# A change to a kernel

A Trainium2 kernel in Tile for eight cores. Each change is traced through the code before it is run; then its result is given, and at the end why.

## The inputs

From the reference program:

~~~python
D_MODEL = 1024
BATCH = 1
SEQ = 512
DEPTH = 1
N_MEM = 256
GRID_W = 64
HY_W = 512
NA_HEADS = 8
NA_HEAD_DIM = 64
NA_W = NA_HEADS * NA_HEAD_DIM
NA_WIN_ROWS = 8
NA_WIN_COLS = 16
SC_W = 512
XA_HEADS = 4
XA_HEAD_DIM = D_MODEL // XA_HEADS
D_FF = 2816
HY_ORDER = 2
HY_EMB = 33
HY_HIDDEN = 64
HY_FAST_DECAY = 0.3
HY_SLOW_DECAY = 1.5
HY_TARGET = 1e-2
N_BRANCH = 3
EPS = 1e-6
PROJ_W = 3 * HY_W + 3 * NA_W + 3 * SC_W + N_BRANCH * D_MODEL
kernel_name = "hybrid_hyena_natten_shortconv_encoder"
_drawn_inputs = setup_float32
def setup_float32(seed: int = 0) -> dict:
    key = jax.random.key(0)
    ks = jax.random.split(key, 24)
    def nrm(k, shape, scale):
        return jax.random.normal(k, shape, jnp.float32) * scale
    return {
        "x": nrm(ks[0], (BATCH, SEQ, D_MODEL), 1.0),
        "mem": nrm(ks[1], (BATCH, N_MEM, D_MODEL), 1.0),
        "norm_gains": 1.0 + nrm(ks[2], (DEPTH, 6, D_MODEL), 0.05),
        "mem_norm": 1.0 + nrm(ks[3], (DEPTH, D_MODEL), 0.05),
        "w_in": nrm(ks[4], (DEPTH, D_MODEL, PROJ_W), D_MODEL ** -0.5),
        "gate_bias": nrm(ks[5], (DEPTH, N_BRANCH, D_MODEL), 0.02),
        "hy_short_w": nrm(ks[6], (DEPTH, 3, 3 * HY_W), 3 ** -0.5),
        "hy_w1": nrm(ks[7], (DEPTH, HY_EMB, HY_HIDDEN), HY_EMB ** -0.5),
        "hy_b1": nrm(ks[8], (DEPTH, HY_HIDDEN), 0.02),
        "hy_w2": nrm(ks[9], (DEPTH, HY_HIDDEN, HY_HIDDEN), HY_HIDDEN ** -0.5),
        "hy_b2": nrm(ks[10], (DEPTH, HY_HIDDEN), 0.02),
        "hy_w3": nrm(ks[11], (DEPTH, HY_HIDDEN, 2 * HY_ORDER * HY_W), 0.05 * HY_HIDDEN ** -0.5),
        "hy_freq": 1.0 + nrm(ks[12], (DEPTH, 2, HY_HIDDEN), 0.05),
        "hy_bias": nrm(ks[13], (DEPTH, HY_ORDER, HY_W), 0.1),
        "na_rpb": nrm(ks[14], (DEPTH, NA_HEADS, 2 * NA_WIN_ROWS - 1, 2 * NA_WIN_COLS - 1), 0.02),
        "sc_conv_w": nrm(ks[15], (DEPTH, 3, SC_W), 3 ** -0.5),
        "w_branch": nrm(ks[16], (DEPTH, N_BRANCH, HY_W, D_MODEL), HY_W ** -0.5),
        "w_out": nrm(ks[17], (DEPTH, D_MODEL, D_MODEL), D_MODEL ** -0.5),
        "xa_wq": nrm(ks[18], (DEPTH, D_MODEL, D_MODEL), D_MODEL ** -0.5),
        "xa_wkv": nrm(ks[19], (DEPTH, D_MODEL, 2 * D_MODEL), D_MODEL ** -0.5),
        "xa_wo": nrm(ks[20], (DEPTH, D_MODEL, D_MODEL), D_MODEL ** -0.5),
        "ffn_up": nrm(ks[21], (DEPTH, D_MODEL, 2 * D_FF), D_MODEL ** -0.5),
        "ffn_conv": nrm(ks[22], (DEPTH, 3, 2 * D_FF), 3 ** -0.5),
        "ffn_down": nrm(ks[23], (DEPTH, D_FF, D_MODEL), D_FF ** -0.5),
    }
def setup_float32(seed=0):
    import zlib
    import numpy as np
    out = dict(_drawn_inputs(seed))
    spreads = {}
    factors = {'gate_bias': 8.0, 'hy_b1': 8.0, 'hy_b2': 8.0, 'hy_freq': 8.0, 'na_rpb': 26.761}
    for name, (base, spread) in spreads.items():
        noise = np.random.default_rng([zlib.crc32(name.encode()), seed]).standard_normal(out[name].shape)
        drawn = base * np.exp(spread * noise) if base else spread * noise
        out[name] = __import__('jax').numpy.asarray(drawn.astype(out[name].dtype))
    for name, factor in factors.items():
        out[name] = (out[name] * factor).astype(out[name].dtype)
    return out
def setup_inputs():
    return {k: jnp.asarray(v).astype(jnp.bfloat16) for k, v in setup_float32(0).items()}
~~~

## The kernel

This version passes the check below. Parts that the changes do not touch are left out, as marked.

~~~python
import math
import ml_dtypes
import numpy as np
import concourse.bass as bass
from concourse import mybir
BF = mybir.dt.bfloat16
F32 = mybir.dt.float32
ALU = mybir.AluOpType
ACT = mybir.ActivationFunctionType
AX = mybir.AxisListType
G = [list(range(8))]
EPS = 1e-6
MAGIC = 12582912.0
ALL = ("core_a", "core_b", "hbm")
PAIR = ("core_a", "core_b")
W0 = (0, 8, 24, 32)
def input_shard_spec():
    return {
        "hy_bias": (None, None, ALL),
        "na_rpb": (None, ALL, None, None),
        "sc_conv_w": (None, None, ALL),
        "mem": (None, "hbm", None),
        "xa_wq": (None, None, PAIR),
        "xa_wo": (None, PAIR, None),
        "ffn_down": (None, ALL, None),
    }
def _consts():
    i = np.arange(512)
    ang = np.pi * np.outer(2 * i + 1, 2 * i + 1) / 2048.0
    dft = np.cos(ang).reshape(4, 128, 512).transpose(1, 0, 2)
    dft = np.ascontiguousarray(dft.reshape(128, 2048)).astype(ml_dtypes.bfloat16)
    w = np.pi * (2 * i + 1) / 1024.0
    cw = (np.cos(w / 2) / 512).reshape(4, 128).T
    sw = (np.sin(w / 2) / 512).reshape(4, 128).T
    fcst = np.ascontiguousarray(np.concatenate([cw, sw, -cw, 1.0 - 2.0 * (np.arange(128)[:, None] % 2)], 1)).astype(np.float32)
    f32 = np.float32
    t = np.linspace(0.0, 1.0, 512, dtype=f32)[:, None]
    ww = (2.0 * math.pi * np.arange(512, dtype=f32)[:, None] / 512).astype(f32)
    f = np.linspace(1e-4, 15, 16, dtype=f32)[None, :]
    z = np.concatenate([t, np.cos(f * ww), -np.sin(f * ww)], -1).astype(f32)
    zh = z.astype(ml_dtypes.bfloat16)
    zl = (z - zh.astype(f32)).astype(ml_dtypes.bfloat16)
    z66 = np.ascontiguousarray(np.concatenate([zh.T, zl.T], 1))
    deltas = np.abs(np.linspace(math.log(1e-2) / 1.5, math.log(1e-2) / 0.3, 512, dtype=f32))
    dec = np.exp(-t * deltas[None, :]).astype(f32)
    dec = np.ascontiguousarray(dec.reshape(4, 128, 8, 64).transpose(2, 1, 0, 3).reshape(8, 128, 256))
    ident = np.eye(128, dtype=f32)
    masks = np.zeros((3, 8, 16, 8, 32), f32)
    for n, ti in enumerate((0, 1, 3)):
        c = 16 * ti + np.arange(16)
        cs = np.clip(c - 8, 0, 48)
        kc = W0[ti] + np.arange(32)
        ok = (kc[None] >= cs[:, None]) & (kc[None] < cs[:, None] + 16)
        masks[n] = np.where(ok, 0.0, -1e30)[None, :, None, :]
    masks = masks.reshape(3, 128, 256)[:, ::-1].transpose(1, 0, 2).reshape(128, 768)
    cpk = np.ascontiguousarray(np.concatenate([ident, masks, ident[::-1]], 1)).astype(ml_dtypes.bfloat16)
    return dft, fcst, z66, dec, cpk
def kernel(tc, ins, outs):
    nc = tc.nc
    V, S, T, P, SY = nc.vector, nc.scalar, nc.tensor, nc.gpsimd, nc.sync
    dft_d, fc_d, z_d, dec_d, cpk_d = _consts()
    dft_d = nc.inline_tensor(dft_d, name="c_dft")
    fc_d = nc.inline_tensor(fc_d, name="c_fc")
    z_d = nc.inline_tensor(z_d, name="c_z")
    dec_d = nc.inline_tensor(dec_d, name="c_dec")
    cpk_d = nc.inline_tensor(cpk_d, name="c_pk")
    scr2 = nc.dram_tensor("rpb_win", [3, 16, 480], BF)
    scr = nc.dram_tensor("rpb_pad", [15, 64], BF)
    ds = bass.ds
    from contextlib import ExitStack
    with ExitStack() as es:
        main_pool = es.enter_context(tc.sbuf_pool(name="sb", bufs=1))
        wk2 = es.enter_context(tc.sbuf_pool(name="wk", bufs=2))
        es2 = ExitStack()
        pp = [
# ... lines 76 to 79 left out
        def sb(shape, dt=BF, name=None):
            return cur[0].tile(shape, dt, name=name)
        def msb(shape, dt=BF, name=None):
            return main_pool.tile(shape, dt, name=name)
        def mm():
            return pp[0].tile([128, 512], F32, name="mm")
        def tp():
            return pp[1].tile([128, 1024], BF, name="tp")
# ... lines 88 to 96 left out
        dft = msb([128, 2, 4, 512], name="dft")
        hT = msb([128, 8, 512], name="hT")
        w_in = ins["w_in"][0].rearrange("(k p) n -> p k n", p=128)
        def load_w(name, cols, width, off):
            w = wtiles.get(name)
            if w is None:
                w = sb([128, 8, len(cols) * width], name=name)
            for n, c in enumerate(cols):
                SY.dma_start(out=w[:, :, n * width : (n + 1) * width], in_=w_in[:, :, ds(off + c, width)])
            return w
        zt = sb([33, 2, 512], name="zt")
        SY.dma_start(out=zt[:], in_=z_d[:, :].rearrange("p (a t) -> p a t", a=2))
        w1s = sb([33, 64], name="w1s")
        SY.dma_start(out=w1s[:], in_=ins["hy_w1"][0])
        ident_t = msb([128, 128], name="ident_t")
        SY.dma_start(out=ident_t[:], in_=cpk_d[:, 0:128])
        ident = ident_t[:]
        warmt = msb([128, 512], name="warmt")
# ... lines 115 to 118 left out
        P.dma_start(out=prf[2:4], in_=ins["hy_freq"][0].unsqueeze(1).to_broadcast([2, 2, 64]))
# ... lines 120 to 122 left out
        for hf in range(2):
# ... lines 124 to 126 left out
        P.dma_start(out=pad[:, 16:47], in_=ins["na_rpb"][0, 0])
        w2f = sb([128, 128], F32, name="w2f")
# ... lines 129 to 133 left out
        mhalf = msb([128, 1], F32, name="mhalf")
        V.memset(mhalf[:], -0.5)
        pid = SY.partition_id()
        o64 = pid * 64
        wT0 = load_w("wT0", (0, 512), 64, o64)
        SY.dma_start(out=prow[0:48, :], in_=ins["norm_gains"][0].rearrange("a (k p) -> (a k) p", p=128))
        hs = ins["hy_short_w"][0].rearrange("a (g c) -> a g c", g=3)
        SY.dma_start(out=prow[48:51, :].rearrange("a (g c) -> a g c", g=2), in_=hs[:, 0:2, ds(o64, 64)])
        SY.dma_start(out=prow[51:54, 0:64], in_=hs[:, 2, ds(o64, 64)])
        SY.dma_start(out=dft[:, 0], in_=dft_d[:, :].rearrange("p (k f) -> p k f", k=4))
        fcst = sb([128, 13], F32, name="fcst")
        SY.dma_start(out=fcst[:], in_=fc_d[:, :])
        wT1 = load_w("wT1", (1536, 2048), 64, o64)
        w3 = sb([128, 4, 64], name="w3")
        for hf in range(2):
            SY.dma_start(
                out=w3[64 * hf : 64 * hf + 64], in_=ins["hy_w3"][0].rearrange("p (g c) -> p g c", g=4)[:, :, ds(o64, 64)]
            )
        dec = sb([128, 4, 64], F32, name="dec")
        SY.dma_start(out=dec[:], in_=dec_d[ds(pid, 1), :, :].rearrange("o p (t c) -> p (o t) c", t=4))
        brow = sb([1, 128], name="brow")
        SY.dma_start(out=brow[:], in_=ins["hy_bias"][:, :, :].rearrange("o a c -> o (a c)"))
        SY.dma_start(out=scr[:, :], in_=pad[:])
        wnv = load_w("wnv", (2560,), 64, o64)
        prow3 = msb([14, 128], name="prow3")
        P.memset(prow3[:], 0)
        prow2 = msb([18, 128], name="prow2")
        P.memset(prow2[:], 0)
        P.dma_start(out=prow3[0:8, :], in_=ins["mem_norm"][0].rearrange("(k p) -> k p", p=128))
        gb = ins["gate_bias"][0].rearrange("a n -> (a n)")
        SY.dma_start(out=prow3[8:11, :], in_=gb[ds(pid * 384, 384)].rearrange("(a p) -> a p", a=3))
        P.dma_start(out=prow3[11:14, 0:64], in_=ins["sc_conv_w"][0])
        wT3 = load_w("wT3", (1024, 3072), 64, o64)
        nb = sb([128, 3, 256], name="nb")
# ... lines 168 to 170 left out
        cpk = sb([128, 896], name="cpk")
        SY.dma_start(out=cpk[:], in_=cpk_d[:, 128:1024])
# ... lines 173 to 175 left out
        mem = sb([128, 1024], name="mem")
        SY.dma_start(out=mem[:], in_=ins["mem"][0])
        hd2 = nc.s_assert_within(pid >> 1, 0, 3) * 256
        wkv = ins["xa_wkv"][0].rearrange("(k p) n -> p k n", p=128)
        SY.dma_start(out=wk[:], in_=wkv[:, :, ds(hd2, 256)])
        SY.dma_start(out=wq[:], in_=ins["xa_wq"][0].rearrange("(k p) n -> p k n", p=128))
        wG = load_w("wG", (0,), 384, pid * 384 + 4608)
        wb = msb([128, 3, 4, 1024], name="wb")
        for b in range(3):
            SY.dma_start(out=wb[:, b], in_=ins["w_branch"][0, b].rearrange("(a p) n -> p a n", p=128))
        wv = sb([128, 8, 256], name="wv_sb")
        SY.dma_start(out=wv[:], in_=wkv[:, :, ds(hd2 + 1024, 256)])
        xres = msb([128, 512], name="xres")
        for c in range(2):
            SY.dma_start(
                out=xres[64 * c : 64 * c + 64, :], in_=ins["x"][0, ds(o64, 64), 512 * c : 512 * c + 512]
            )
        grow = msb([128, 3, 512], name="grow")
        for c in range(2):
            SY.dma_start(
                out=grow[64 * c : 64 * c + 64],
                in_=ins["norm_gains"][0, 1:6:2, 512 * c : 512 * c + 512].unsqueeze(0).to_broadcast([64, 3, 512]),
            )
        fcv = ins["ffn_conv"][0].rearrange("a (g c) -> a g c", g=2)
        for a in range(3):
            SY.dma_start(
                out=prow2[4 * a : 4 * a + 4, :],
                in_=fcv[a, :, ds(pid * 352, 256)].rearrange("g (j c) -> g j c", j=2),
            )
            SY.dma_start(out=prow2[12 + 2 * a : 14 + 2 * a, 0:96], in_=fcv[a, :, ds(pid * 352 + 256, 96)])
        wout = msb([128, 8, 1024], name="wout")
        wor = ins["w_out"][0].rearrange("(a p) n -> p a n", p=128)
        SY.dma_start(out=wout[:, 0:2], in_=wor[:, 0:2])
        mo = es.enter_context(tc.manual_schedule(engines={T.engine}))
        em = ExitStack()
        em.enter_context(tc.manual_schedule(engines={V.engine, S.engine}))
        def warm(n):
            p_ = mm()
            for _ in range(n):
                T.matmul(p_[:], warmt[:, 0:128], warmt[:], start=True, stop=True)
        warm(6)
        def params_mm(src, n):
            t_ = mm()
            T.matmul(t_[:, 0:n], src, ident[0:n, 0:n], start=True, stop=True)
            return t_
        def params_ev(t_, n):
            g_ = msb([128, n], F32, name="gc%d" % n)
            V.tensor_copy(g_[:], t_[:, 0:n])
            return g_
        def params(src, n):
            return params_ev(params_mm(src, n), n)
        def sin_arg(p_, col):
            y = wk2.tile([128, 256], F32, name="fy")
            V.tensor_scalar(y[:], p_[:, 0:256], fq[:, col : col + 1], bq[:, col : col + 1], op0=ALU.mult, op1=ALU.add)
            n_ = wk2.tile([128, 256], F32, name="fn")
            V.tensor_scalar(n_[:], y[:], MAGIC, MAGIC, op0=ALU.add, op1=ALU.subtract)
            V.tensor_tensor(y[:], y[:], n_[:], op=ALU.subtract)
            return y[:]
        def sin_layer(p_, col, dst):
            return S.activation(dst[:], sin_arg(p_, col), ACT.Sin, scale=6.283185)
        p2 = mm()
        for hf in range(2):
            for a in range(2):
                T.matmul(
                    p2[64 * hf : 64 * hf + 64, 0:256], w1s[:], zt[:, a, 256 * hf : 256 * hf + 256],
                    start=(a == 0), stop=(a == 1),
                )
        warm(6)
        xn = x_sb
        xss = sb([128, 5], F32, name="xss")
        xrs = sb([128, 4], F32, name="xrs")
        def x_sq(t):
            c = slice(t, t + 1)
            junk = wk2.tile([128, 1024], BF, name="junk")
            if t == 3:
# ... lines 251 to 262 left out
        def x_sqrt(t):
            c = slice(t, t + 1)
            S.activation(xrs[:, c], xss[:, c], ACT.Sqrt, scale=1.0 / 1024, bias=epst[:])
        def x_scale(t):
            c = slice(t, t + 1)
            V.reciprocal(xrs[:, c], xrs[:, c])
            V.tensor_scalar(xn[:, t, :], x_sb[:, t, :], xrs[:, c], None, op0=ALU.mult)
        hbank = [tp() for _ in range(4)]
        def x_tr(t):
            for k in range(8):
                o = (k % 2) * 512 + t * 128
                T.transpose(hbank[k // 2][:, o : o + 128], xn[:, t, k * 128 : k * 128 + 128], ident)
# ... lines 275 to 297 left out
        def gain(n):
            return gc[:, 8 * n : 8 * n + 8]
        fq = sb([128, 2], F32, name="fq")
        V.tensor_scalar(fq[:], pf[:, 2:4], 1.0 / (2 * math.pi), None, op0=ALU.mult)
        bq = sb([128, 2], F32, name="bq")
        V.tensor_tensor(bq[:], pf[:, 0:2], fq[:], op=ALU.mult)
        for hf in range(2):
            q = slice(64 * hf, 64 * hf + 64)
            P.tensor_copy(w2f[q, q], w2b[q, :])
        warm(2)
        h1 = sb([128, 256], F32, name="h1")
        y1 = sin_arg(p2, 0)
        for k in (2, 3, 0, 6, 1, 4, 5, 7):
            src = hbank[k // 2][:, (k % 2) * 512 : (k % 2) * 512 + 512]
            if k in (2, 3, 6, 7):
                S.activation(hT[:, k, :], src, ACT.Copy, scale=gc[:, k : k + 1])
                if k == 6:
                    S.activation(h1[:], y1, ACT.Sin, scale=6.283185)
            else:
                V.tensor_scalar(hT[:, k, :], src, gc[:, k : k + 1], None, op0=ALU.mult)
# ... lines 318 to 324 left out
        gsend = sb([128, 8, 3, 64], name="gsend")
        def ysl(p0, p1, b):
            return ysend[p0:p1, :, b, :]
        def proj(w, c0, c1):
            p_ = mm()
            ks = (2, 3, 0, 6, 1, 4, 7, 5)
            for k in ks:
                T.matmul(p_[0 : c1 - c0, :], w[:, k, c0:c1], hT[:, k, :], start=(k == ks[0]), stop=(k == ks[-1]))
            return p_
        def conv3(dst, src, taps, m):
            S.activation(dst[0:m, :], src[0:m, :], ACT.Copy, scale=taps[1])
            V.scalar_tensor_tensor(dst[0:m, 1:512], src[0:m, 0:511], taps[0], dst[0:m, 1:512], op0=ALU.mult, op1=ALU.add)
            V.scalar_tensor_tensor(dst[0:m, 0:511], src[0:m, 1:512], taps[2], dst[0:m, 0:511], op0=ALU.mult, op1=ALU.add)
        c0 = sb([128, 514], name="c0")
        V.memset(c0[:, 0:514:513], 0)
        for k in range(3):
            P.tensor_scalar(dft[:, 1, k, :], dft[:, 0, k, ::-1], fcst[:, 12:13], None, op0=ALU.mult)
        pT0 = mm()
        ks = (2, 3, 0, 6, 1, 4, 7, 5)
        p2 = mm()
        for k in ks:
            T.matmul(pT0[:], wT0[:, k, :], hT[:, k, :], start=(k == ks[0]), stop=(k == ks[-1]))
            if k == ks[-2]:
                T.matmul(p2[:, 0:256], w2f[:], h1[:], start=True, stop=True)
        h2 = sb([128, 256], BF, name="h2")
        last_sin = sin_layer(p2, 1, h2)
        V.tensor_scalar(dft[:, 1, 3, :], dft[:, 0, 3, ::-1], fcst[:, 12:13], None, op0=ALU.mult)
        pT1 = proj(wT1, 0, 128)
        gc3 = params(prow3[:], 14)
        gbh = msb([128, 3], F32, name="gbh")
        P.tensor_scalar(gbh[:], gc3[:, 8:11], 0.5, None, op0=ALU.mult)
        S.activation(c0[:, 1:513], pT0[:], ACT.Copy)
        S.preload_act_table(ACT.Exp)
        hd = sb([128, 4, 4, 64], F32, name="hd")
        for t2 in range(2):
            p_ = mm()
            q = slice(64 * t2, 64 * t2 + 64)
            for tt in range(2):
                T.matmul(
                    p_[:, tt * 256 : tt * 256 + 256], h2[q, tt * 128 : tt * 128 + 128],
                    w3[q].rearrange("p g c -> p (g c)"), start=True, stop=True,
                )
            for tt in range(2):
                t = 2 * t2 + tt
                V.tensor_tensor(
                    hd[:, t],
                    p_[:, tt * 256 : tt * 256 + 256].rearrange("p (g c) -> p g c", g=4),
                    dec[:, t, :].unsqueeze(1).to_broadcast([128, 4, 64]),
                    op=ALU.mult,
                )
        hdv = hd[:].rearrange("p t (d o) c -> p t d (o c)", d=2)
        V.memset(hdv[0:1, 0, 1, :], 0)
        V.tensor_tensor(hdv[0:1, 0, 0, :], hdv[0:1, 0, 0, :], brow[:], op=ALU.add)
        hpm = sb([128, 4, 2, 128], name="hpm")
        V.tensor_tensor(hpm[:, :, 0, :], hdv[:, :, 0, :], hdv[:, :, 1, :], op=ALU.add)
        V.tensor_tensor(hpm[:, :, 1, :], hdv[:, :, 0, :], hdv[:, :, 1, :], op=ALU.subtract)
        qT = sb([64, 512], name="qT")
        kT = sb([64, 512], name="kT")
        S.activation(
            qT[:].rearrange("p (i r c) -> p i r c", i=4, r=8),
            pT1[0:64, :].rearrange("p (r i c) -> p i r c", r=8, i=4),
            ACT.Copy,
            scale=0.125,
        )
        S.activation(kT[:], pT1[64:128, :], ACT.Copy)
        pv0 = mm()
        for t in range(4):
# ... lines 392 to 409 left out
        for i in range(4):
# ... lines 411 to 413 left out
            )
        kre = sb([128, 2, 4, 64], F32, name="kre")
        kim = sb([128, 2, 4, 64], F32, name="kim")
        for ft in range(4):
            p_ = mm()
            for cs in range(2):
                for k in range(4):
                    T.matmul(
                        p_[:, cs * 256 : cs * 256 + 256],
                        dft[:, cs, k, ft * 128 : ft * 128 + 128],
                        hpm[:, k].rearrange("p a c -> p (a c)"),
                        start=(k == 0),
                        stop=(k == 3),
                    )
            pv = p_[:].rearrange("p (s h o c) -> p s h o c", s=2, h=2, o=2)
            ka = wk2.tile([128, 2, 2, 64], F32, name="ka")
            S.activation(ka[:, 0], pv[:, 0, 0], ACT.Copy, scale=fcst[:, ft : ft + 1])
            S.activation(ka[:, 1], pv[:, 1, 1], ACT.Copy, scale=fcst[:, 8 + ft : 9 + ft])
            V.scalar_tensor_tensor(kre[:, :, ft], pv[:, 1, 0], fcst[:, 4 + ft : 5 + ft], ka[:, 0], op0=ALU.mult, op1=ALU.add)
            V.scalar_tensor_tensor(kim[:, :, ft], pv[:, 0, 1], fcst[:, 4 + ft : 5 + ft], ka[:, 1], op0=ALU.mult, op1=ALU.add)
        def spectrum(rhs, o, yri):
            zz = [mm(), mm()]
            for cs in range(2):
                for ft in range(4):
                    for k in range(4):
                        T.matmul(
                            zz[cs][:, ft * 64 : ft * 64 + 64],
                            dft[:, cs, k, ft * 128 : ft * 128 + 128],
                            rhs(k),
                            start=(k == 0),
                            stop=(k == 3),
                        )
            kr = kre[:, o].rearrange("p f c -> p (f c)")
            ki = kim[:, o].rearrange("p f c -> p (f c)")
            za = wk2.tile([128, 2, 256], BF, name="za")
            zb = wk2.tile([128, 2, 256], BF, name="zb")
            V.tensor_tensor(za[:, 0], zz[0][:, 0:256], kr, op=ALU.mult)
            V.tensor_tensor(zb[:, 1], zz[0][:, 0:256], ki, op=ALU.mult)
            V.tensor_tensor(zb[:, 0], zz[1][:, 0:256], ki, op=ALU.mult)
            V.tensor_tensor(yri[:, 0], za[:, 0], zb[:, 0], op=ALU.add)
            V.tensor_tensor(za[:, 1], zz[1][:, 0:256], kr, op=ALU.mult)
            V.tensor_tensor(yri[:, 1], za[:, 1], zb[:, 1], op=ALU.subtract)
        yri = sb([128, 2, 256], name="yri")
        spectrum(lambda k: vx[:, k, 0:64], 0, yri)
        nbm = sb([128, 3, 256], name="nbm")
        P.tensor_tensor(nbm[:], nb[:], cpk[:, 0:768].rearrange("p (a b) -> p a b", a=3), op=ALU.add)
        k3 = kT[:].rearrange("p (r c) -> p r c", r=8)
        pr = sb([128, 4, 256], name="pr")
# ... lines 462 to 484 left out
        for t in range(4):
            n_ = 0
            for cs in range(2):
                for ft in range(4):
# ... lines 489 to 494 left out
                    )
                    n_ += 1
        z2 = sb([128, 4, 64], name="z2")
        V.tensor_tensor(z2[:], zp[:, 0:256].rearrange("p (t c) -> p t c", t=4), vx[:, :, 64:128], op=ALU.mult)
        V.reciprocal(prc[:], psm[:])
        for i in range(4):
            V.tensor_scalar(pr[:, i, :], pr[:, i, :], prc[:, i : i + 1], None, op0=ALU.mult)
        x2c = sb([64, 512], name="x2c")
        conv3(x2c, pT3, [gc[0:64, 51 + a : 52 + a] for a in range(3)], 64)
        mss = sb([128, 1], F32, name="mss")
        junk = wk2.tile([128, 1024], BF, name="junk")
        S.activation(junk[:], mem[:], ACT.Square, accum_out=mss[:])
        V.tensor_scalar(mss[:], mss[:], 1.0 / 1024, EPS, op0=ALU.mult, op1=ALU.add)
        P.tensor_tensor(mss[:], mss[:], mhalf[:], op=ALU.pow)
        V.tensor_scalar(mem[:], mem[:], mss[:], None, op0=ALU.mult)
        bg = sb([64, 512], name="bg")
        S.activation(bg[:], pT3[64:128, :], ACT.Copy)
        pT2 = proj(wT2, 0, 128)
        yri2 = sb([128, 2, 256], name="yri2")
# ... lines 514 to 527 left out
        def gate(b):
            pg = proj(wG, 128 * b, 128 * b + 128)
            return lambda: S.activation(
                gsend[:, :, b, :], pg[:].rearrange("p (s r) -> p s r", s=8), ACT.Tanh, bias=gbh[:, b : b + 1], scale=0.5
            )
# ... lines 533 to 556 left out
        py = mm()
        n_ = 0
        for cs in range(2):
# ... lines 560 to 566 left out
        for hf in range(2):
# ... lines 568 to 575 left out
        SY.dma_start(out=wo[:], in_=ins["xa_wo"][0].rearrange("(k p) n -> p k n", p=128))
        def exchange2(dsts, srcs, **kw):
            with tc.collective(replica_groups=G, shared_outs=dsts, sems=len(dsts)) as cc:
                incs = [cc.remote_dma_broadcast_einops(d, x, remote_sem=r, **kw) for d, x, r in zip(dsts, srcs, cc.sems)]
                for d, r, inc in zip(dsts, cc.sems, incs):
                    cc.wait_inc(r, inc, acquire=[d])
        def exchange(dst, src, stream=None, **kw):
            with tc.collective(replica_groups=G, shared_outs=[dst], sems=1, stream=stream) as cc:
                (r,) = cc.sems
                inc = cc.remote_dma_broadcast_einops(dst, src, remote_sem=r, **kw)
                cc.wait_inc(r, inc, acquire=[dst])
# ... lines 587 to 589 left out
        for k in range(8):
            T.transpose(t_[:, k * 128 : k * 128 + 128], mem[:, k * 128 : k * 128 + 128], ident)
        V.tensor_tensor(
            memT[:, 0:4, :], t_[:, 0:512].rearrange("p (k m) -> p k m", k=4),
            gc3[:, 0:4].unsqueeze(2).to_broadcast([128, 4, 128]), op=ALU.mult,
        )
        for k in range(4, 8):
            S.activation(memT[:, k, :], t_[:, k * 128 : k * 128 + 128], ACT.Copy, scale=gc3[:, k : k + 1])
        gate(2)()
        V.tensor_copy(wout[0:1, 2, 0:1], gsend[0:1, 0, 2, 0:1])
        SY.dma_start(out=wout[:, 2:8], in_=wor[:, 2:8])
        yrecv = msb([128, 8, 3, 64], name="yrecv")
        grecv = msb([128, 8, 3, 64], name="grecv")
        yr_ = yrecv[:].rearrange("p s b r -> p s (b r)")
        gr_ = grecv[:].rearrange("p s b r -> p s (b r)")
        a2a = "R p S f -> S p R f"
        with tc.collective(replica_groups=G, shared_outs=[yr_, gr_], sems=2) as cc:
            r0, r1 = cc.sems
            i0 = cc.remote_dma_broadcast_einops(yr_, ysend[:].rearrange("p s b r -> p s (b r)"), remote_sem=r0, rearrange=a2a)
            i1 = cc.remote_dma_broadcast_einops(gr_, gsend[:].rearrange("p s b r -> p s (b r)"), remote_sem=r1, rearrange=a2a)
            cc.wait_inc(r0, i0, acquire=[yr_])
            cc.wait_inc(r1, i1, acquire=[gr_])
# ... lines 612 to 625 left out
        p_ = mm()
# ... lines 627 to 682 left out
        def halves_mm(terms):
            p_ = mm()
            n = len(terms)
            for i, (lhs, rhs) in enumerate(terms):
                for c in range(2):
                    T.matmul(p_[64 * c : 64 * c + 64, :], lhs, rhs(c), start=(i == 0), stop=(i == n - 1))
            return p_
        def rstd(ss, bias, name):
            p_ = mm()
            n = len(ss)
            for i, a in enumerate(ss):
                T.matmul(p_[:, 0:1], pairm[:], a, start=(i == 0), stop=(i == n - 1))
            rs = msb([128, 1], F32, name=name)
            rstd.last = S.activation(rs[:], p_[:, 0:1], ACT.Sqrt, scale=1.0 / 1024, bias=bias[:])
            V.reciprocal(rs[:], rs[:])
            return rs
        wk3 = [wk2]
        def sumsq(src, name):
            ss = msb([128, 1], F32, name=name)
            junk = wk3[0].tile([128, 512], BF, name="junk3")
            S.activation(junk[:], src, ACT.Square, accum_out=ss[:])
            return ss[:]
        def norm_residual(p_, bias, g, res, name, mid=None):
# ... lines 706 to 714 left out
            def fin():
                V.scalar_tensor_tensor(of[:], og[:], rs[:], res, op0=ALU.mult, op1=ALU.add)
# ... lines 717 to 722 left out
        def u_out(c):
            S.activation(usend[:, :, c, :], pu[c][:].rearrange("p (q n) -> p q n", q=2), ACT.Copy)
# ... lines 725 to 727 left out
        xT1 = msb([128, 4, 2, 64], name="xT1")
# ... lines 729 to 745 left out
        es2.close()
        pp[0] = es.enter_context(tc.psum_pool(name="ps2", bufs=7, reuse_waits="tile"))
        pp[1] = es.enter_context(tc.psum_pool(name="tpp2", bufs=1, reuse_waits="tile"))
        cur[0] = es.enter_context(tc.sbuf_pool(name="late", bufs=1, reuse_waits="tile"))
        wk3[0] = es.enter_context(tc.sbuf_pool(name="wk3", bufs=2, reuse_waits="tile"))
        rs2 = rstd([ss2], epst, "rs2")
        with tc.issue_after(rstd.last.ins):
            S.preload_act_table(ACT.Exp)
        nm2 = sb([128, 2], F32, name="nm2")
        px = sb([128, 2, 256], name="px")
        pxs = sb([128, 2], F32, name="pxs")
        pxT = sb([128, 4, 128], name="pxT")
        scs = [mm(), mm()]
        for q in range(2):
# ... lines 760 to 769 left out
        for h in range(2):
            V.tensor_reduce(nm2[:, h : h + 1], scs[h][:, 0:256], axis=AX.X, op=ALU.max, negate=True)
            V.tensor_scalar(nm2[:, h : h + 1], nm2[:, h : h + 1], rs2[:], None, op0=ALU.mult)
            lasta = S.activation(
                px[:, h, :], scs[h][:, 0:256], ACT.Exp, bias=nm2[:, h : h + 1], scale=rs2[:], accum_out=pxs[:, h : h + 1]
            )
            V.reciprocal(pxs[:, h : h + 1], pxs[:, h : h + 1])
            V.tensor_scalar(px[:, h, :], px[:, h, :], pxs[:, h : h + 1], None, op0=ALU.mult)
            warm(4)
            for mt in range(2):
                T.transpose(t_[:, (2 * h + mt) * 128 : (2 * h + mt + 1) * 128], px[:, h, mt * 128 : mt * 128 + 128], ident)
            V.tensor_copy(pxT[:, 2 * h : 2 * h + 2], t_[:, h * 256 : h * 256 + 256].rearrange("p (a c) -> p a c", a=2))
        with tc.issue_after(lasta.ins):
            S.preload_act_table(ACT.Sqrt)
        wup = sb([128, 8, 2, 352], name="wup")
        V.tensor_copy(wup[0:1, 0, :, 0], pxT[0:1, 2, 0:2])
        ffu = ins["ffn_up"][0].rearrange("(k p) (g n) -> p k g n", p=128, g=2)
        for g in range(2):
            SY.dma_start(out=wup[:, :, g, :], in_=ffu[:, :, g, ds(pid * 352, 352)])
        wdn = sb([128, 3, 1024], name="wdn")
        V.tensor_copy(wdn[0:1, 0:2, 0], pxT[0:1, 2, 0:2])
        V.tensor_copy(wdn[0:1, 2, 0:2], pxT[0:1, 2, 0:2])
        for j, m in ((0, 128), (1, 128), (2, 96)):
            SY.dma_start(out=wdn[0:m, j, :], in_=ins["ffn_down"][0, 128 * j : 128 * j + m, :])
        pX = mm()
        for q in range(2):
            for n, (h, mt) in enumerate([(h, mt) for h in (0, 2, 1, 3) for mt in range(2)]):
                for c in range(2):
                    T.matmul(
                        pX[64 * c : 64 * c + 64, 256 * q : 256 * q + 256],
                        pxT[:, 2 * (h % 2) + mt, 64 * (h // 2) : 64 * (h // 2) + 64],
                        u_all[q][:, 2 * h + mt, 256 * c : 256 * c + 256],
                        start=(q == 0 and n == 0), stop=(q == 1 and n == 7),
# ... lines 803 to 834 left out
        JM = ((0, 128), (1, 128), (2, 96))
        ups = [(j, m, g, mm()) for j, m in JM for g in range(2)]
        def up_part(t, q):
            j, m, g, p_ = t
            for jj in range(2):
                for c in range(2):
                    T.matmul(
                        p_[0:m, :], wup[:, c * 4 + 2 * q + jj, g, 128 * j : 128 * j + m], halls[q][:, :, jj, c, :],
                        start=(q == 0 and jj == 0 and c == 0), stop=(q == 1 and jj == 1 and c == 1),
                    )
        for t in ups[:2]:
            up_part(t, 0)
        for i, t in enumerate(ups):
# ... lines 848 to 851 left out
            cv = wk3[0].tile([128, 512], BF, name="cv%d" % g)
            cols = [(4 * a + 2 * g + j) if j < 2 else (12 + 2 * a + g) for a in range(3)]
            conv3(cv, p_, [gf[0:m, c : c + 1] for c in cols], m)
            if g == 0:
                ge = wk3[0].tile([128, 512], BF, name="ge")
# ... lines 857 to 888 left out
        def down_out(q):
            per = 512 // pieces[q][1]
            for b in range(8 // per):
                src = pds[q][b][:].rearrange("p (s f) -> p s f", s=per)
                if b % 2:
                    V.tensor_copy(dsends[q][:, per * b : per * b + per, :], src)
                else:
                    S.activation(dsends[q][:, per * b : per * b + per, :], src, ACT.Copy)
# ... lines 897 to 912 left out
        for q, (n0, nw) in enumerate(pieces):
# ... lines 914 to 917 left out
            junk = wk3[0].tile([128, 512], BF, name="junk3")
# ... lines 919 to 938 left out
~~~

## The check

Each version is built for the chip and then run in the instruction-level simulator with its race detector on. The run must end, and the outputs must be finite and agree with the reference within bounds. A version can fail by a data race, a semaphore race, a deadlock, NaN or inf, wrong values, a read of memory that it has not written, or a refusal by the build. The simulator fills memory that was never written with NaN and refuses most reads of bytes that still belong to an earlier tile. Tile gives a tile its slot at its first write; tiles of one tag take their slots in the order in which the code first writes them, while other ready work may be reordered; a deadlock over slots is found when the kernel is built. The race detector takes semaphore waits and drains, with what follows from them, as order. Queue order serves between TensorE's matmuls and transposes, except in the row-tile case below; on another engine it does not order a compute instruction's write after an earlier compute instruction's read, whatever the distance. It also counts as data races, when nothing orders them, two engines on one PSUM bank and 32-partition quadrant, reads included; two matmuls from different row tiles of one tiling mode into one bank and quadrant; and two Pool instructions in which different Q7 cores both read or both write the same 16 partitions, the cores being counted from each operand's start partition. A wait on an engine's compute instruction covers its earlier compute instructions. Most reads of SBUF or PSUM bytes last written under another tensor's name are refused, padding included.

## Change 1, to the kernel above

~~~diff
--- before.py
+++ after.py
@@ -29,21 +29,23 @@
     ang = np.pi * np.outer(2 * i + 1, 2 * i + 1) / 2048.0
     dft = np.cos(ang).reshape(4, 128, 512).transpose(1, 0, 2)
     dft = np.ascontiguousarray(dft.reshape(128, 2048)).astype(ml_dtypes.bfloat16)
-    w = np.pi * (2 * i + 1) / 1024.0
-    cw = (np.cos(w / 2) / 512).reshape(4, 128).T
-    sw = (np.sin(w / 2) / 512).reshape(4, 128).T
-    fcst = np.ascontiguousarray(np.concatenate([cw, sw, -cw, 1.0 - 2.0 * (np.arange(128)[:, None] % 2)], 1)).astype(np.float32)
+    cn = np.cos(np.pi * np.outer(i, 2 * i + 1) / 1024.0).reshape(4, 128, 512).transpose(1, 0, 2)
+    cn = np.ascontiguousarray(cn.reshape(128, 2048)).astype(ml_dtypes.bfloat16)
+    sgn = 1.0 - 2.0 * (np.arange(128)[:, None] % 2)
+    fcst = np.ascontiguousarray(np.concatenate([sgn, -sgn / 512], 1)).astype(np.float32)
     f32 = np.float32
     t = np.linspace(0.0, 1.0, 512, dtype=f32)[:, None]
     ww = (2.0 * math.pi * np.arange(512, dtype=f32)[:, None] / 512).astype(f32)
     f = np.linspace(1e-4, 15, 16, dtype=f32)[None, :]
     z = np.concatenate([t, np.cos(f * ww), -np.sin(f * ww)], -1).astype(f32)
+    z = np.concatenate([z, z[:1]], 0)
     zh = z.astype(ml_dtypes.bfloat16)
     zl = (z - zh.astype(f32)).astype(ml_dtypes.bfloat16)
     z66 = np.ascontiguousarray(np.concatenate([zh.T, zl.T], 1))
     deltas = np.abs(np.linspace(math.log(1e-2) / 1.5, math.log(1e-2) / 0.3, 512, dtype=f32))
     dec = np.exp(-t * deltas[None, :]).astype(f32)
-    dec = np.ascontiguousarray(dec.reshape(4, 128, 8, 64).transpose(2, 1, 0, 3).reshape(8, 128, 256))
+    dec = np.stack([dec, np.concatenate([np.zeros_like(dec[:1]), dec[:0:-1]], 0)])
+    dec = np.ascontiguousarray(dec.reshape(2, 4, 128, 8, 64).transpose(3, 2, 0, 1, 4).reshape(8, 128, 512))
     ident = np.eye(128, dtype=f32)
     masks = np.zeros((3, 8, 16, 8, 32), f32)
     for n, ti in enumerate((0, 1, 3)):
@@ -54,13 +56,14 @@
         masks[n] = np.where(ok, 0.0, -1e30)[None, :, None, :]
     masks = masks.reshape(3, 128, 256)[:, ::-1].transpose(1, 0, 2).reshape(128, 768)
     cpk = np.ascontiguousarray(np.concatenate([ident, masks, ident[::-1]], 1)).astype(ml_dtypes.bfloat16)
-    return dft, fcst, z66, dec, cpk
+    return dft, fcst, z66, dec, cpk, cn
 def kernel(tc, ins, outs):
     nc = tc.nc
     V, S, T, P, SY = nc.vector, nc.scalar, nc.tensor, nc.gpsimd, nc.sync
-    dft_d, fc_d, z_d, dec_d, cpk_d = _consts()
+    dft_d, fc_d, z_d, dec_d, cpk_d, cn_d = _consts()
     dft_d = nc.inline_tensor(dft_d, name="c_dft")
     fc_d = nc.inline_tensor(fc_d, name="c_fc")
+    cn_d = nc.inline_tensor(cn_d, name="c_cn")
     z_d = nc.inline_tensor(z_d, name="c_z")
     dec_d = nc.inline_tensor(dec_d, name="c_dec")
     cpk_d = nc.inline_tensor(cpk_d, name="c_pk")
@@ -104,7 +107,7 @@
             for n, c in enumerate(cols):
                 SY.dma_start(out=w[:, :, n * width : (n + 1) * width], in_=w_in[:, :, ds(off + c, width)])
             return w
-        zt = sb([33, 2, 512], name="zt")
+        zt = sb([33, 2, 513], name="zt")
         SY.dma_start(out=zt[:], in_=z_d[:, :].rearrange("p (a t) -> p a t", a=2))
         w1s = sb([33, 64], name="w1s")
         SY.dma_start(out=w1s[:], in_=ins["hy_w1"][0])
@@ -141,7 +144,7 @@
         SY.dma_start(out=prow[48:51, :].rearrange("a (g c) -> a g c", g=2), in_=hs[:, 0:2, ds(o64, 64)])
         SY.dma_start(out=prow[51:54, 0:64], in_=hs[:, 2, ds(o64, 64)])
         SY.dma_start(out=dft[:, 0], in_=dft_d[:, :].rearrange("p (k f) -> p k f", k=4))
-        fcst = sb([128, 13], F32, name="fcst")
+        fcst = sb([128, 2], F32, name="fcst")
         SY.dma_start(out=fcst[:], in_=fc_d[:, :])
         wT1 = load_w("wT1", (1536, 2048), 64, o64)
         w3 = sb([128, 4, 64], name="w3")
@@ -149,12 +152,16 @@
             SY.dma_start(
                 out=w3[64 * hf : 64 * hf + 64], in_=ins["hy_w3"][0].rearrange("p (g c) -> p g c", g=4)[:, :, ds(o64, 64)]
             )
-        dec = sb([128, 4, 64], F32, name="dec")
-        SY.dma_start(out=dec[:], in_=dec_d[ds(pid, 1), :, :].rearrange("o p (t c) -> p (o t) c", t=4))
+        dec = sb([128, 2, 4, 64], F32, name="dec")
+        SY.dma_start(
+            out=dec[:].rearrange("p a t c -> p (a t c)"), in_=dec_d[ds(pid, 1), :, :].rearrange("o p f -> (o p) f")
+        )
         brow = sb([1, 128], name="brow")
         SY.dma_start(out=brow[:], in_=ins["hy_bias"][:, :, :].rearrange("o a c -> o (a c)"))
         SY.dma_start(out=scr[:, :], in_=pad[:])
         wnv = load_w("wnv", (2560,), 64, o64)
+        cn = sb([128, 4, 512], name="cn")
+        SY.dma_start(out=cn[:], in_=cn_d[:, :].rearrange("p (k f) -> p k f", k=4))
         prow3 = msb([14, 128], name="prow3")
         P.memset(prow3[:], 0)
         prow2 = msb([18, 128], name="prow2")
@@ -185,27 +192,21 @@
             SY.dma_start(out=wb[:, b], in_=ins["w_branch"][0, b].rearrange("(a p) n -> p a n", p=128))
         wv = sb([128, 8, 256], name="wv_sb")
         SY.dma_start(out=wv[:], in_=wkv[:, :, ds(hd2 + 1024, 256)])
+        wout = msb([128, 8, 1024], name="wout")
+        wor = ins["w_out"][0].rearrange("(a p) n -> p a n", p=128)
+        SY.dma_start(out=wout[:, 0:3], in_=wor[:, 0:3])
         xres = msb([128, 512], name="xres")
         for c in range(2):
             SY.dma_start(
                 out=xres[64 * c : 64 * c + 64, :], in_=ins["x"][0, ds(o64, 64), 512 * c : 512 * c + 512]
             )
         grow = msb([128, 3, 512], name="grow")
+        gns = ins["norm_gains"][0, 1:6:2, :]
         for c in range(2):
             SY.dma_start(
-                out=grow[64 * c : 64 * c + 64],
-                in_=ins["norm_gains"][0, 1:6:2, 512 * c : 512 * c + 512].unsqueeze(0).to_broadcast([64, 3, 512]),
-            )
-        fcv = ins["ffn_conv"][0].rearrange("a (g c) -> a g c", g=2)
-        for a in range(3):
-            SY.dma_start(
-                out=prow2[4 * a : 4 * a + 4, :],
-                in_=fcv[a, :, ds(pid * 352, 256)].rearrange("g (j c) -> g j c", j=2),
-            )
-            SY.dma_start(out=prow2[12 + 2 * a : 14 + 2 * a, 0:96], in_=fcv[a, :, ds(pid * 352 + 256, 96)])
-        wout = msb([128, 8, 1024], name="wout")
-        wor = ins["w_out"][0].rearrange("(a p) n -> p a n", p=128)
-        SY.dma_start(out=wout[:, 0:2], in_=wor[:, 0:2])
+                out=grow[64 * c : 64 * c + 64, 0, :],
+                in_=gns[0:1, 512 * c : 512 * c + 512].to_broadcast([64, 512]),
+            )
         mo = es.enter_context(tc.manual_schedule(engines={T.engine}))
         em = ExitStack()
         em.enter_context(tc.manual_schedule(engines={V.engine, S.engine}))
@@ -225,9 +226,9 @@
         def params(src, n):
             return params_ev(params_mm(src, n), n)
         def sin_arg(p_, col):
-            y = wk2.tile([128, 256], F32, name="fy")
-            V.tensor_scalar(y[:], p_[:, 0:256], fq[:, col : col + 1], bq[:, col : col + 1], op0=ALU.mult, op1=ALU.add)
-            n_ = wk2.tile([128, 256], F32, name="fn")
+            y = wk2.tile([128, 257], F32, name="fy")
+            V.tensor_scalar(y[:], p_[:, 0:257], fq[:, col : col + 1], bq[:, col : col + 1], op0=ALU.mult, op1=ALU.add)
+            n_ = wk2.tile([128, 257], F32, name="fn")
             V.tensor_scalar(n_[:], y[:], MAGIC, MAGIC, op0=ALU.add, op1=ALU.subtract)
             V.tensor_tensor(y[:], y[:], n_[:], op=ALU.subtract)
             return y[:]
@@ -237,7 +238,7 @@
         for hf in range(2):
             for a in range(2):
                 T.matmul(
-                    p2[64 * hf : 64 * hf + 64, 0:256], w1s[:], zt[:, a, 256 * hf : 256 * hf + 256],
+                    p2[64 * hf : 64 * hf + 64, 0:257], w1s[:], zt[:, a, 256 * hf : 256 * hf + 257],
                     start=(a == 0), stop=(a == 1),
                 )
         warm(6)
@@ -305,7 +306,7 @@
             q = slice(64 * hf, 64 * hf + 64)
             P.tensor_copy(w2f[q, q], w2b[q, :])
         warm(2)
-        h1 = sb([128, 256], F32, name="h1")
+        h1 = sb([128, 257], F32, name="h1")
         y1 = sin_arg(p2, 0)
         for k in (2, 3, 0, 6, 1, 4, 5, 7):
             src = hbank[k // 2][:, (k % 2) * 512 : (k % 2) * 512 + 512]
@@ -338,46 +339,53 @@
         c0 = sb([128, 514], name="c0")
         V.memset(c0[:, 0:514:513], 0)
         for k in range(3):
-            P.tensor_scalar(dft[:, 1, k, :], dft[:, 0, k, ::-1], fcst[:, 12:13], None, op0=ALU.mult)
+            P.tensor_scalar(dft[:, 1, k, :], dft[:, 0, k, ::-1], fcst[:, 0:1], None, op0=ALU.mult)
         pT0 = mm()
         ks = (2, 3, 0, 6, 1, 4, 7, 5)
         p2 = mm()
         for k in ks:
             T.matmul(pT0[:], wT0[:, k, :], hT[:, k, :], start=(k == ks[0]), stop=(k == ks[-1]))
             if k == ks[-2]:
-                T.matmul(p2[:, 0:256], w2f[:], h1[:], start=True, stop=True)
-        h2 = sb([128, 256], BF, name="h2")
-        last_sin = sin_layer(p2, 1, h2)
-        V.tensor_scalar(dft[:, 1, 3, :], dft[:, 0, 3, ::-1], fcst[:, 12:13], None, op0=ALU.mult)
+                T.matmul(p2[:, 0:257], w2f[:], h1[:], start=True, stop=True)
+        w3p = sb([128, 2, 128], name="w3p")
+        w3v = w3[:].rearrange("p (d o) c -> p d (o c)", d=2)
+        V.tensor_tensor(w3p[:, 0, :], w3v[:, 0, :], w3v[:, 1, :], op=ALU.add)
+        V.tensor_tensor(w3p[:, 1, :], w3v[:, 0, :], w3v[:, 1, :], op=ALU.subtract)
+        h2 = sb([128, 257], BF, name="h2")
+        y2 = sin_arg(p2, 1)
+        S.activation(h2[:], y2, ACT.Sin, scale=6.283185)
+        h2r = sb([128, 256], BF, name="h2r")
+        S.activation(h2r[:], y2[:, 256:0:-1], ACT.Sin, scale=6.283185)
+        V.tensor_scalar(dft[:, 1, 3, :], dft[:, 0, 3, ::-1], fcst[:, 0:1], None, op0=ALU.mult)
         pT1 = proj(wT1, 0, 128)
         gc3 = params(prow3[:], 14)
         gbh = msb([128, 3], F32, name="gbh")
         P.tensor_scalar(gbh[:], gc3[:, 8:11], 0.5, None, op0=ALU.mult)
         S.activation(c0[:, 1:513], pT0[:], ACT.Copy)
         S.preload_act_table(ACT.Exp)
-        hd = sb([128, 4, 4, 64], F32, name="hd")
+        hpm = sb([128, 4, 2, 128], name="hpm")
+        php = [mm(), mm()]
         for t2 in range(2):
-            p_ = mm()
             q = slice(64 * t2, 64 * t2 + 64)
-            for tt in range(2):
-                T.matmul(
-                    p_[:, tt * 256 : tt * 256 + 256], h2[q, tt * 128 : tt * 128 + 128],
-                    w3[q].rearrange("p g c -> p (g c)"), start=True, stop=True,
-                )
+            r = slice(64 - 64 * t2, 128 - 64 * t2)
             for tt in range(2):
                 t = 2 * t2 + tt
-                V.tensor_tensor(
-                    hd[:, t],
-                    p_[:, tt * 256 : tt * 256 + 256].rearrange("p (g c) -> p g c", g=4),
-                    dec[:, t, :].unsqueeze(1).to_broadcast([128, 4, 64]),
-                    op=ALU.mult,
-                )
-        hdv = hd[:].rearrange("p t (d o) c -> p t d (o c)", d=2)
-        V.memset(hdv[0:1, 0, 1, :], 0)
-        V.tensor_tensor(hdv[0:1, 0, 0, :], hdv[0:1, 0, 0, :], brow[:], op=ALU.add)
-        hpm = sb([128, 4, 2, 128], name="hpm")
-        V.tensor_tensor(hpm[:, :, 0, :], hdv[:, :, 0, :], hdv[:, :, 1, :], op=ALU.add)
-        V.tensor_tensor(hpm[:, :, 1, :], hdv[:, :, 0, :], hdv[:, :, 1, :], op=ALU.subtract)
+                T.matmul(
+                    php[0][:, t * 128 : t * 128 + 128], h2[q, tt * 128 : tt * 128 + 128], w3p[q, 0, :], start=True, stop=True
+                )
+                T.matmul(
+                    php[1][:, t * 128 : t * 128 + 128], h2r[r, tt * 128 : tt * 128 + 128], w3p[r, 1, :], start=True, stop=True
+                )
+        ph0 = mm()
+        T.matmul(ph0[0:1, 0:128], h2[0:64, 0:1], w3v[0:64, 0, :], start=True, stop=True)
+        for a in range(2):
+            V.tensor_tensor(
+                hpm[:, :, a, :].rearrange("p t (o c) -> p t o c", o=2),
+                php[a][:].rearrange("p (t o c) -> p t o c", t=4, o=2),
+                dec[:, a].unsqueeze(2).to_broadcast([128, 4, 2, 64]),
+                op=ALU.mult,
+            )
+        V.tensor_tensor(hpm[0:1, 0, 0, :], ph0[0:1, 0:128], brow[:], op=ALU.add)
         qT = sb([64, 512], name="qT")
         kT = sb([64, 512], name="kT")
         S.activation(
@@ -414,23 +422,22 @@
             )
         kre = sb([128, 2, 4, 64], F32, name="kre")
         kim = sb([128, 2, 4, 64], F32, name="kim")
-        for ft in range(4):
+        for f2 in range(2):
             p_ = mm()
-            for cs in range(2):
+            for ff in range(2):
+                ft = 2 * f2 + ff
                 for k in range(4):
                     T.matmul(
-                        p_[:, cs * 256 : cs * 256 + 256],
-                        dft[:, cs, k, ft * 128 : ft * 128 + 128],
+                        p_[:, ff * 256 : ff * 256 + 256],
+                        cn[:, k, ft * 128 : ft * 128 + 128],
                         hpm[:, k].rearrange("p a c -> p (a c)"),
                         start=(k == 0),
                         stop=(k == 3),
                     )
-            pv = p_[:].rearrange("p (s h o c) -> p s h o c", s=2, h=2, o=2)
-            ka = wk2.tile([128, 2, 2, 64], F32, name="ka")
-            S.activation(ka[:, 0], pv[:, 0, 0], ACT.Copy, scale=fcst[:, ft : ft + 1])
-            S.activation(ka[:, 1], pv[:, 1, 1], ACT.Copy, scale=fcst[:, 8 + ft : 9 + ft])
-            V.scalar_tensor_tensor(kre[:, :, ft], pv[:, 1, 0], fcst[:, 4 + ft : 5 + ft], ka[:, 0], op0=ALU.mult, op1=ALU.add)
-            V.scalar_tensor_tensor(kim[:, :, ft], pv[:, 0, 1], fcst[:, 4 + ft : 5 + ft], ka[:, 1], op0=ALU.mult, op1=ALU.add)
+            pv = p_[:].rearrange("p (f s o c) -> p f s o c", f=2, s=2, o=2)
+            for o in range(2):
+                S.activation(kre[:, o, 2 * f2 : 2 * f2 + 2, :], pv[:, :, 0, o, :], ACT.Copy, scale=1.0 / 512)
+                V.tensor_scalar(kim[:, o, 2 * f2 : 2 * f2 + 2, :], pv[:, :, 1, o, :], fcst[:, 1:2], None, op0=ALU.mult)
         def spectrum(rhs, o, yri):
             zz = [mm(), mm()]
             for cs in range(2):
@@ -455,6 +462,12 @@
             V.tensor_tensor(yri[:, 1], za[:, 1], zb[:, 1], op=ALU.subtract)
         yri = sb([128, 2, 256], name="yri")
         spectrum(lambda k: vx[:, k, 0:64], 0, yri)
+        mss = sb([128, 1], F32, name="mss")
+        junk = wk2.tile([128, 1024], BF, name="junk")
+        S.activation(junk[:], mem[:], ACT.Square, accum_out=mss[:])
+        V.tensor_scalar(mss[:], mss[:], 1.0 / 1024, EPS, op0=ALU.mult, op1=ALU.add)
+        P.tensor_tensor(mss[:], mss[:], mhalf[:], op=ALU.pow)
+        V.tensor_scalar(mem[:], mem[:], mss[:], None, op0=ALU.mult)
         nbm = sb([128, 3, 256], name="nbm")
         P.tensor_tensor(nbm[:], nb[:], cpk[:, 0:768].rearrange("p (a b) -> p a b", a=3), op=ALU.add)
         k3 = kT[:].rearrange("p (r c) -> p r c", r=8)
@@ -501,12 +514,6 @@
             V.tensor_scalar(pr[:, i, :], pr[:, i, :], prc[:, i : i + 1], None, op0=ALU.mult)
         x2c = sb([64, 512], name="x2c")
         conv3(x2c, pT3, [gc[0:64, 51 + a : 52 + a] for a in range(3)], 64)
-        mss = sb([128, 1], F32, name="mss")
-        junk = wk2.tile([128, 1024], BF, name="junk")
-        S.activation(junk[:], mem[:], ACT.Square, accum_out=mss[:])
-        V.tensor_scalar(mss[:], mss[:], 1.0 / 1024, EPS, op0=ALU.mult, op1=ALU.add)
-        P.tensor_tensor(mss[:], mss[:], mhalf[:], op=ALU.pow)
-        V.tensor_scalar(mem[:], mem[:], mss[:], None, op0=ALU.mult)
         bg = sb([64, 512], name="bg")
         S.activation(bg[:], pT3[64:128, :], ACT.Copy)
         pT2 = proj(wT2, 0, 128)
@@ -596,8 +603,8 @@
         for k in range(4, 8):
             S.activation(memT[:, k, :], t_[:, k * 128 : k * 128 + 128], ACT.Copy, scale=gc3[:, k : k + 1])
         gate(2)()
-        V.tensor_copy(wout[0:1, 2, 0:1], gsend[0:1, 0, 2, 0:1])
-        SY.dma_start(out=wout[:, 2:8], in_=wor[:, 2:8])
+        V.tensor_copy(wout[0:1, 3, 0:1], gsend[0:1, 0, 2, 0:1])
+        SY.dma_start(out=wout[:, 3:8], in_=wor[:, 3:8])
         yrecv = msb([128, 8, 3, 64], name="yrecv")
         grecv = msb([128, 8, 3, 64], name="grecv")
         yr_ = yrecv[:].rearrange("p s b r -> p s (b r)")
@@ -751,6 +758,29 @@
         rs2 = rstd([ss2], epst, "rs2")
         with tc.issue_after(rstd.last.ins):
             S.preload_act_table(ACT.Exp)
+        V.tensor_copy(grow[0:1, 1:3, 0], xT1[0:1, 0, 0, 0:2])
+        for c in range(2):
+            SY.dma_start(
+                out=grow[64 * c : 64 * c + 64, 1:3, :],
+                in_=gns[1:3, 512 * c : 512 * c + 512].unsqueeze(0).to_broadcast([64, 2, 512]),
+            )
+        wup = sb([128, 8, 2, 352], name="wup")
+        V.tensor_copy(wup[0:1, 0, :, 0], xT1[0:1, 0, 0, 0:2])
+        ffu = ins["ffn_up"][0].rearrange("(k p) (g n) -> p k g n", p=128, g=2)
+        for g in range(2):
+            SY.dma_start(out=wup[:, :, g, :], in_=ffu[:, :, g, ds(pid * 352, 352)])
+        wdn = sb([128, 3, 1024], name="wdn")
+        V.tensor_copy(wdn[0:1, 0:2, 0], xT1[0:1, 0, 0, 0:2])
+        V.tensor_copy(wdn[0:1, 2, 0:2], xT1[0:1, 0, 0, 0:2])
+        for j, m in ((0, 128), (1, 128), (2, 96)):
+            SY.dma_start(out=wdn[0:m, j, :], in_=ins["ffn_down"][0, 128 * j : 128 * j + m, :])
+        fcv = ins["ffn_conv"][0].rearrange("a (g c) -> a g c", g=2)
+        for a in range(3):
+            SY.dma_start(
+                out=prow2[4 * a : 4 * a + 4, :],
+                in_=fcv[a, :, ds(pid * 352, 256)].rearrange("g (j c) -> g j c", j=2),
+            )
+            SY.dma_start(out=prow2[12 + 2 * a : 14 + 2 * a, 0:96], in_=fcv[a, :, ds(pid * 352 + 256, 96)])
         nm2 = sb([128, 2], F32, name="nm2")
         px = sb([128, 2, 256], name="px")
         pxs = sb([128, 2], F32, name="pxs")
@@ -775,22 +805,12 @@
             )
             V.reciprocal(pxs[:, h : h + 1], pxs[:, h : h + 1])
             V.tensor_scalar(px[:, h, :], px[:, h, :], pxs[:, h : h + 1], None, op0=ALU.mult)
-            warm(4)
+            warm(4 - 2 * h)
             for mt in range(2):
                 T.transpose(t_[:, (2 * h + mt) * 128 : (2 * h + mt + 1) * 128], px[:, h, mt * 128 : mt * 128 + 128], ident)
             V.tensor_copy(pxT[:, 2 * h : 2 * h + 2], t_[:, h * 256 : h * 256 + 256].rearrange("p (a c) -> p a c", a=2))
         with tc.issue_after(lasta.ins):
             S.preload_act_table(ACT.Sqrt)
-        wup = sb([128, 8, 2, 352], name="wup")
-        V.tensor_copy(wup[0:1, 0, :, 0], pxT[0:1, 2, 0:2])
-        ffu = ins["ffn_up"][0].rearrange("(k p) (g n) -> p k g n", p=128, g=2)
-        for g in range(2):
-            SY.dma_start(out=wup[:, :, g, :], in_=ffu[:, :, g, ds(pid * 352, 352)])
-        wdn = sb([128, 3, 1024], name="wdn")
-        V.tensor_copy(wdn[0:1, 0:2, 0], pxT[0:1, 2, 0:2])
-        V.tensor_copy(wdn[0:1, 2, 0:2], pxT[0:1, 2, 0:2])
-        for j, m in ((0, 128), (1, 128), (2, 96)):
-            SY.dma_start(out=wdn[0:m, j, :], in_=ins["ffn_down"][0, 128 * j : 128 * j + m, :])
         pX = mm()
         for q in range(2):
             for n, (h, mt) in enumerate([(h, mt) for h in (0, 2, 1, 3) for mt in range(2)]):
~~~

### Trace

1. The diff in order.
- `_consts`: adds `cn` [128,2048], `fcst` becomes 2 columns, `z` gains a row (513), `dec` gains a reversed half.
- `zt` [33,2,513], `fcst` [128,2], `dec` [128,2,4,64], new tile `cn` and its DMA.
- `wout` first part becomes 0:3, moved up. `grow` loads row 0 only. The `ffn_conv` loads into `prow2` move later.
- `sin_arg`, `p2`, `h1`, `h2` go to 257 columns. New `h2r`, `w3p`.
- `hd` is removed; `php` (two banks, tag `mm`) and `ph0` (one) are added; `hpm` is written straight from PSUM.
- `kre`/`kim` use two banks instead of four; `ka` is removed.
- The `mss` block moves up. `wout` tail becomes 3:8. `wup`, `wdn`, `grow[:,1:3]`, `prow2` loads land after `rs2`. `warm(4 - 2 * h)`.

2. Constants. `z` is (513,33), so `z66` is (33,1026) and splits as a=2, t=513. `dec` stacks to (2,512,512), reshapes to (2,4,128,8,64), transposes to (8,128,2,4,64): 512 per partition, as the tile holds. `cn` row i = k*128+p matches `hpm[:, k]`. Shapes agree.

3. Is the reversed index right? For hf=0, `zt[..., 0:257]` holds times 0..256; for hf=1, 256..512, where 512 is the copy of time 0. `y2[:, 256:0:-1]` puts local 256-n at n. For t2=0, r=64:128: n=0 gives time 512, multiplied by the zero row of `dec`; n=1 gives 511; n=255 gives 257. For t2=1, r=0:64: n=0 gives 256, n=255 gives 1. So position m holds time 512-m, as `dec[:0:-1]` does. Correct.

4. Is the spectrum the same? Previously the real part was cos(w/2)·C + sin(w/2)·S = cos(pi m(2f+1)/1024), now direct, scale 1/512. Imaginary: with m = 512-m', sin becomes (-1)^f cos(pi m'(2f+1)/1024); f = ft*128+p has the parity of p, and `-sgn / 512` in `fcst[:, 1:2]` supplies the sign. Time 0 of the even part is overwritten by `ph0` (forward filter only, decay 1) plus `brow`, as the removed memset and add gave. Values agree.

5. Operands. `p_[:, 0:257]` is 1028 bytes, inside a bank. `hpm` products take one PSUM input and one SBUF input. `ph0` plus `brow` likewise. `w3p` adds two SBUF inputs starting on partition 0. `fcst[:, 0:1]` now carries the sign that column 12 carried. `S.activation` on a reversed SBUF view has a unit negative step. All legal.

6. Now the `php` matmuls. `php = [mm(), mm()]` is two tiles, one bank each (512 fp32). The loop by hand:
- t2=0: q=0:64, r=64:128. t=0: `php[0][:, 0:128]` from rows 0:64; `php[1][:, 0:128]` from rows 64:128. t=1: `php[0][:, 128:256]` from rows 0:64; `php[1][:, 128:256]` from rows 64:128.
- t2=1: q=64:128, r=0:64. t=2: `php[0][:, 256:384]` from rows 64:128; `php[1][:, 256:384]` from rows 0:64. t=3 the same at 384:512.
So `php[0]` receives two matmuls from row tile 0 and two from row tile 64; `php[1]` the other way round. Each output has M=128, so all four quadrants of the bank are written by both row tiles, in one tiling mode (64 rows by 128 columns).

7. Does anything order t=1 against t=2 on `php[0]`? The instruction between them is `php[1]` from rows 64:128, another TensorE matmul with no wait on completion. The operands `h2`, `h2r`, `w3p` are complete before the loop's first use, so waits on them order nothing between these matmuls. The columns are disjoint, but the unit is bank and quadrant. The Trainium skill, page "PSUM — Partial Sum Buffer", says different row tiles cannot access one bank at the same time and that software must synchronize them; two such writes in one bank and quadrant raise the collision. Program order between TensorE instructions is enough except across row tiles, and Tile gives only queue order here.

8. Did the version before do this? There, `p_ = mm()` stood inside the `t2` loop, so rows 0:64 wrote one bank and rows 64:128 another. The two banks per half are what the change lost. Could `php[0]` and `php[1]` alternate safely? Between themselves yes, being different banks; within either bank the row tile switches at t2=1. The suspicion stands.

9. `ph0`: K=64 on rows 0:64, M=1, its own bank; no clash with `php`. For slots, pT0, p2, pT1 and the `gc3` tile precede `php`; their readers on S (`c0`, `qT`, `kT`) and V (`sin_arg`, `gc3` copy) do not need `php` products of a later instruction, so no cycle shows. The pool's count is left out.

10. `kre`/`kim`: f2=0 covers ft 0,1; f2=1 covers 2,3. Each group ends k=3 before the next `start` in other columns, with full 128-row contraction. S and V read the same bank; Tile serializes two engines on one bank. Closed.

11. Moved loads. `wout[:, 0:3]` and the copy to `wout[0:1, 3, 0:1]` plus 3:8 cover all eight. `grow[:, 1:3]` is written in full after the marker copy. `wup` and `wdn` keep their writers. The reader of `prow2` that produces `gf`, and any use of `last_sin`, fall in lines left out; neither is judged. `mem` is scaled before its transposes as before. Growth from `cn` (4 KiB) is met by the loss of `hd` (4 KiB).

12. Weighing: the arithmetic, shapes and moved loads hold in the printed lines. The certain fault is in the `php` loop: matmuls from row tiles 0 and 64 write the same bank and quadrants with no wait between, twice, on every schedule because TensorE is in code order. The forecast is a data race reported on the PSUM bank of `php[0]` at t=2, with `php[1]` alike.

Verdict before the run: it fails with a data race (chance of passing: 4 in 100).

### Result

The version failed with a data race.

~~~text
concourse.bass_interp.WorkerRaceCondition: Worker process crashed during simulation: 1 (exit code 1), 2 (exit code 1), 3 (exit code 1), 4 (exit code 1), 5 (exit code 1), 6 (exit code 1), 7 (exit code 1), 8 (exit code 1)
Worker 1 raised bass_rust.PsumBankConflict: PSUM bank conflict (core 0): PE WRITE(mm_399) and the earlier PE WRITE(mm_399) both use PSUM bank 2, partitions 0-31, and nothing orders them: the earlier instruction is PE instruction #151 and engine PE is only synchronized with PE instructions through #127. PSUM collision: two Tensor Engine matmuls from different row tiles (stationary operands at SBUF partitions 0 and 64, tiling mode 64x128) write the same PSUM bank quadrant (partitions 0-127 and 0-127) without ordering. The PE array runs different row tiles of one tiling mode concurrently; on trn2 [cut]
Prior Instruction I-403 :  PE Matmult out=[dt.float32@mm_399_set+128:[[512, 128], [1, 128]]] in=[dt.bfloat16@w3p_368_set:[[256, 64], [1, 128]], dt.bfloat16@h2_371_set+128:[[257, 64], [1, 128]]] start_tensor_calc=True stop_tensor_calc=True tile_size=(64, 128) tile_position=(0, 0) ldweights=False  layer=timed_kernel
Current Instruction I-405 :  PE Matmult out=[dt.float32@mm_399_set+256:[[512, 128], [1, 128]]] in=[dt.bfloat16@w3p_368_set+16384:[[256, 64], [1, 128]], dt.bfloat16@h2_371_set+16448:[[257, 64], [1, 128]]] start_tensor_calc=True stop_tensor_calc=True tile_size=(64, 128) tile_position=(64, 0) ldweights=False  layer=timed_kernel
Prior Instruction Traceback:
File "kernel.py", line 373, in kernel
T.matmul(
Current Instruction Traceback:
File "kernel.py", line 373, in kernel
T.matmul(
(The
~~~

## Trying a fix

Steps 6 and 7 found this: I-403 is `php[0]` at t=1 (row 0, offset 128), I-405 is t=2 (row 64, offset 256), both on `mm_399`, bank 2. A repair must give each bank one row tile. `php[1]` needs it too; the message is cut.

~~~diff
--- before.py
+++ after.py
@@ -372,18 +372,19 @@
                 t = 2 * t2 + tt
                 T.matmul(
-                    php[0][:, t * 128 : t * 128 + 128], h2[q, tt * 128 : tt * 128 + 128], w3p[q, 0, :], start=True, stop=True
+                    php[t2][:, t * 128 : t * 128 + 128], h2[q, tt * 128 : tt * 128 + 128], w3p[q, 0, :], start=True, stop=True
                 )
                 T.matmul(
-                    php[1][:, t * 128 : t * 128 + 128], h2r[r, tt * 128 : tt * 128 + 128], w3p[r, 1, :], start=True, stop=True
+                    php[1 - t2][:, t * 128 : t * 128 + 128], h2r[r, tt * 128 : tt * 128 + 128], w3p[r, 1, :], start=True, stop=True
                 )
         ph0 = mm()
         T.matmul(ph0[0:1, 0:128], h2[0:64, 0:1], w3v[0:64, 0, :], start=True, stop=True)
-        for a in range(2):
-            V.tensor_tensor(
-                hpm[:, :, a, :].rearrange("p t (o c) -> p t o c", o=2),
-                php[a][:].rearrange("p (t o c) -> p t o c", t=4, o=2),
-                dec[:, a].unsqueeze(2).to_broadcast([128, 4, 2, 64]),
-                op=ALU.mult,
-            )
+        for t2 in range(2):
+            for a in range(2):
+                V.tensor_tensor(
+                    hpm[:, 2 * t2 : 2 * t2 + 2, a, :].rearrange("p t (o c) -> p t o c", o=2),
+                    php[(t2 + a) % 2][:, 256 * t2 : 256 * t2 + 256].rearrange("p (t o c) -> p t o c", t=2, o=2),
+                    dec[:, a, 2 * t2 : 2 * t2 + 2, :].unsqueeze(2).to_broadcast([128, 2, 2, 64]),
+                    op=ALU.mult,
+                )
         V.tensor_tensor(hpm[0:1, 0, 0, :], ph0[0:1, 0:128], brow[:], op=ALU.add)
         qT = sb([64, 512], name="qT")
~~~

`php[0]` now takes only rows 0:64 (`h2` at t=0,1 and `h2r` at t=2,3), and `php[1]` only rows 64:128. The columns stay disjoint, and four half-bank products read the matching tile and `dec` half. No tile is added, so the slot sequence is unchanged. The remaining risk is a later fault that this race hid, mainly whether the moved `prow2` loads still precede the left-out reader that yields `gf`. Chance of passing: 86 in 100.

The patched version passed the check.

The pass confirms that both banks are free of the conflict and that no other fault shows under this check; the patched version was not run on a chip. The patch cures the fault by separating the row tiles, not by a wait between the matmuls. It keeps both banks and gives up two whole-bank products for four half-bank ones. "A repair must give each bank one row tile" is too strong: a wait between the row tiles would also serve.

## Why change 1 failed

The deciding rule stands in the message and in the check's text, and the Trainium skill's PSUM page agrees: queue order does not serve between different row tiles of one tiling mode that write one bank and quadrant. Before the change, `p_ = mm()` inside the `t2` loop gave one bank per row tile.

A chip is exposed too: that page measured error 1004 for such writes at 4 or more fp32 columns, and these have 128. Whether this exact spacing overlaps was not run.

The trace in hindsight. The forecast was right. Steps 6 and 7 decided it, and step 8 correctly named the lost separation of row tiles, though not its count: its "two banks per half" is wrong, since each `t2` half had one bank and the two halves had two between them. Recounted: 257 columns are 1028 bytes; `cn` and `hd` are 4096 bytes each; the reversed indices and the `(-1)^f` sign hold. Step 9 left the slot count open and step 11 left `prow2` and `last_sin` open, because those lines are left out. The patched version differs from the failing one only in the `php` matmuls and their products, so its pass settles those doubts for the simulator.

To carry over. When matmuls that contract over fewer than 128 rows are regrouped into shared PSUM tiles, list for each bank the start partitions of its stationary operands; two row tiles of one tiling mode in one bank and quadrant need a wait or an explicit drain between them, or separate banks or quadrants, even where the columns are disjoint.
